# A change to a kernel

A Trainium2 kernel in Tile for eight cores. Each change is traced through the code before it is run; then its result is given, and at the end why.

## The inputs

From the reference program:

~~~python
D_MODEL = 1024
BATCH = 1
SEQ = 1024
DEPTH = 1
CHUNK = 64
Q_BLOCK = 128
HEAD_DIM = 64
FOX_HEADS = 8
SB_HEADS = 8
FOX_WIDTH = FOX_HEADS * HEAD_DIM
SB_WIDTH = SB_HEADS * HEAD_DIM
MIX_WIDTH = FOX_WIDTH + SB_WIDTH
IN_SPLITS = (FOX_WIDTH, FOX_WIDTH, FOX_WIDTH, FOX_WIDTH, FOX_HEADS,
             SB_WIDTH, SB_WIDTH, SB_WIDTH, SB_WIDTH)
IN_WIDTH = 4 * FOX_WIDTH + FOX_HEADS + 4 * SB_WIDTH
DEEPNORM_ALPHA = (2.0 * DEPTH) ** 0.25
DEEPNORM_BETA = (8.0 * DEPTH) ** -0.25
LN_EPS = 1e-5
kernel_name = "hybrid_fox_stickbreaking_deepnorm_adaln"
_drawn_inputs = setup_float32
def setup_float32(seed: int = 0) -> dict:
    key = jax.random.key(0)
    ks = jax.random.split(key, 16)
    x = jax.random.normal(ks[0], (BATCH, SEQ, D_MODEL), jnp.float32)
    c = jax.random.normal(ks[1], (BATCH, D_MODEL), jnp.float32)
    w_ada = jax.random.normal(ks[2], (DEPTH, D_MODEL, 3 * D_MODEL), jnp.float32) * (0.5 * D_MODEL ** -0.5)
    b_ada = 0.02 * jax.random.normal(ks[3], (DEPTH, 3 * D_MODEL), jnp.float32)
    col_scale = []
    for idx, w in enumerate(IN_SPLITS):
        is_value = idx in (2, 6)
        col_scale.append(jnp.full((w,), DEEPNORM_BETA if is_value else 1.0, jnp.float32))
    col_scale = jnp.concatenate(col_scale)
    w_in = jax.random.normal(ks[4], (DEPTH, D_MODEL, IN_WIDTH), jnp.float32) * (D_MODEL ** -0.5) * col_scale
    b_f = 2.0 + 0.5 * jax.random.normal(ks[5], (DEPTH, FOX_HEADS), jnp.float32)
    w_out = jax.random.normal(ks[6], (DEPTH, MIX_WIDTH, D_MODEL), jnp.float32) * (MIX_WIDTH ** -0.5) * DEEPNORM_BETA
    ln_g = 1.0 + 0.02 * jax.random.normal(ks[7], (DEPTH, D_MODEL), jnp.float32)
    ln_b = 0.02 * jax.random.normal(ks[8], (DEPTH, D_MODEL), jnp.float32)
    return {"x": x, "c": c, "w_ada": w_ada, "b_ada": b_ada, "w_in": w_in, "b_f": b_f,
            "w_out": w_out, "ln_g": ln_g, "ln_b": ln_b}
def setup_float32(seed=0):
    import zlib
    import numpy as np
    out = dict(_drawn_inputs(seed))
    spreads = {}
    factors = {'b_ada': 8.0, 'b_f': 64.0, 'ln_g': 8.19, 'ln_b': 8.56}
    for name, (base, spread) in spreads.items():
        noise = np.random.default_rng([zlib.crc32(name.encode()), seed]).standard_normal(out[name].shape)
        drawn = base * np.exp(spread * noise) if base else spread * noise
        out[name] = __import__('jax').numpy.asarray(drawn.astype(out[name].dtype))
    for name, factor in factors.items():
        out[name] = (out[name] * factor).astype(out[name].dtype)
    return out
def setup_inputs():
    return {k: jnp.asarray(v).astype(jnp.bfloat16) for k, v in setup_float32(0).items()}
~~~

## The kernel

This version passes the check below. Lines that stand in the diff are not repeated here, as marked.

~~~python
import contextlib
from concourse import mybir
import concourse.bass as bass
from concourse import dve_ops
from concourse.masks import make_identity
F32 = mybir.dt.float32
BF = mybir.dt.bfloat16
AF = mybir.ActivationFunctionType
ALU = mybir.AluOpType
ALPHA = 2.0 ** 0.25
EPS = 1e-5
NEG = -1e30
GROUPS = [list(range(8))]
PIECES = [(0, 512), (512, 768), (768, 1024)]
def input_shard_spec():
    cores = ("core_a", "core_b", "hbm")
    return {"c": (None, cores), "w_ada": (None, cores, None)}
def kernel(tc, ins, outs):
    nc = tc.nc
    ET = mybir.EngineType
    pid = nc.sync.partition_id()
    with contextlib.ExitStack() as es:
        sb = es.enter_context(tc.sbuf_pool(name="sb", bufs=1))
        pa = es.enter_context(tc.psum_pool(name="pa", bufs=2))
        pb = es.enter_context(tc.psum_pool(name="pb", bufs=3))
        pc = es.enter_context(tc.psum_pool(name="pc", bufs=1))
        es.enter_context(tc.manual_schedule(engines={ET.PE, ET.Activation, ET.DVE, ET.SP, ET.Pool}))
        _body(tc, nc, ins, outs[0], pid, sb, pa, pb, pc, es)
def _body(tc, nc, ins, out, pid, sb, pa, pb, pc, es):
    x, c, w_ada, b_ada = ins["x"], ins["c"], ins["w_ada"], ins["b_ada"]
    w_in, b_f, w_out = ins["w_in"], ins["b_f"], ins["w_out"]
    ln_g, ln_b = ins["ln_g"], ins["ln_b"]
    V, A, G, PE, SP = nc.vector, nc.scalar, nc.gpsimd, nc.tensor, nc.sync
    def T(shape, dt, name):
        return sb.tile(shape, dt, name=name)
    def PA(name, dt=F32):
        return pa.tile([128, 2, 512], dt, name=name, tag="A")
    def PB(name, dt=F32):
        return pb.tile([128, 512], dt, name=name, tag="B")
    def PC(name, dt=F32):
        return pc.tile([128, 512], dt, name=name, tag="C")
    def after(ins_, on):
        tc.add_manual_dep(ins_.ins, on.ins.name,
                          mybir.DependencyInfo(mybir.DependencyClass.Sync, mybir.DependencyReason.DATA), reason="queue order")
    def mm(out_, lhsT, rhs, start, stop=True, skip=False, **kw):
        return PE.matmul(out_, lhsT=lhsT, rhs=rhs, start=start, stop=stop, skip_group_check=skip, **kw)
    ccol = T([128, 1], BF, "ccol")
    A.dma_start(out=ccol[:], in_=c[0:1, :].rearrange("o p -> p o"))
    bada = T([24, 128], BF, "bada")
    A.dma_start(out=bada[:], in_=b_ada[0].rearrange("(t p) -> t p", p=128))
    xm = T([128, 1024], BF, "xm")
    for i in range(2):
        SP.dma_start(out=xm[:, i * 512:(i + 1) * 512], in_=x[0, bass.ds(pid * 128, 128), i * 512:(i + 1) * 512])
    wa = T([128, 3072], BF, "wa")
    SP.dma_start(out=wa[:, 0:2048], in_=w_ada[0, :, 0:2048])
    W = T([128, 8, 513], BF, "W")
    goff = {0: (0, 2056), 1: (512, 2568), 2: (1536, 3592), 3: (1024, 3080)}
    def loadw(g):
        return [SP.dma_start(
            out=W[:, :, g * 128 + s * 64: g * 128 + (s + 1) * 64],
            in_=w_in[0, :, bass.ds(pid * 64 + goff[g][s], 64)].rearrange("(t p) c -> p t c", p=128)) for s in range(2)]
    loadw(3)
    SP.dma_start(out=W[:, :, 512:513], in_=w_in[0, :, bass.ds(pid + 2048, 1)].rearrange("(t p) c -> p t c", p=128))
    loadw(0)
    pieces = []
    for i, (a0, a1) in enumerate(PIECES):
        R = (a1 - a0) // 8
        nt = 128 // R
        pieces.append(dict(i=i, a0=a0, a1=a1, w=a1 - a0, h=a0 // 512, nj=a1 // 128, R=R, nt=nt, cw=1024 // nt,
                           Y=T([128, a1 - a0], BF, f"Y{i}"), ya=T([128, 8, R], BF, f"ya{i}"),
# ... lines 71 to 78 stand in the diff
    mh = T([128, 1], F32, "mh")
# ... lines 80 to 90 stand in the diff
            mm(d_[:], wrm[:, 0:128], wrm[:], True)
    th = T([128, 1], F32, "th")
    cs = T([128, 1], BF, "cs")
    A.activation(th[:], ccol[:], AF.Tanh, scale=0.5)
    tpc = PC("tpc", BF)
    PE.transpose(tpc[:, 0:24], bada[:], idb[0:24, 0:24])
# ... lines 97 to 106 stand in the diff
    st = T([128, 2, 6], F32, "st")
    mv = T([128, 2], F32, "mv")
    for i in range(2):
        V.bn_stats(st[:, i, :], xm[:, i * 512:(i + 1) * 512])
    V.bn_aggr(mv[:], st[:].rearrange("p a b -> p (a b)"))
    ve1 = T([128, 1], F32, "ve1")
    rs1 = T([128, 1], F32, "rs1")
    V.tensor_scalar(ve1[:], mv[:, 1:2], EPS, None, op0=ALU.add)
    G.tensor_tensor(rs1[:], ve1[:], mh[:], op=ALU.pow)
    pm = PC("pm")
    for j in range(16):
# ... lines 118 to 137 stand in the diff
    SP.dma_start(out=bfc[:], in_=b_f[0:1, bass.ds(pid, 1)].to_broadcast([128, 1]))
    SP.dma_start(out=wa[:, 2048:3072], in_=w_ada[0, :, 2048:3072])
    loadw(2)
    wo = T([128, 8, 1024], BF, "wo")
    wv = w_out[0].rearrange("(s r d) c -> s d r c", s=2, d=64)
    for s in range(2):
        SP.dma_start(out=wo[s * 64:(s + 1) * 64, :, :], in_=wv[s])
    lng, lnb = {}, {}
    for p in pieces:
        i, R, nt, cw = p["i"], p["R"], p["nt"], p["cw"]
        p["xr"] = T([128, cw], BF, f"xr{i}")
        for e in range(nt):
            SP.dma_start(out=p["xr"][e * R:(e + 1) * R, :], in_=x[0, bass.ds(pid * R + p["a0"], R), e * cw:(e + 1) * cw])
        if R not in lng:
            lng[R] = T([128, cw], BF, f"lng{R}")
            lnb[R] = T([128, cw], BF, f"lnb{R}")
            for e in range(nt):
                SP.dma_start(out=lng[R][e * R:(e + 1) * R, :], in_=ln_g[0:1, e * cw:(e + 1) * cw].to_broadcast([R, cw]))
                SP.dma_start(out=lnb[R][e * R:(e + 1) * R, :], in_=ln_b[0:1, e * cw:(e + 1) * cw].to_broadcast([R, cw]))
    rcv_col()
    for r_ in rcv_u:
        r_()
    msum = T([128, 16], F32, "msum")
    V.tensor_reduce(msum[:], allcol[:].rearrange("p r j -> p j r"), axis=mybir.AxisListType.X, op=ALU.add)
    sc1 = T([128, 8], F32, "sc1")
    V.scalar_tensor_tensor(sc1[:], msum[:, 8:16], 1.0, bT[:, 8:16], op0=ALU.add, op1=ALU.add)
# ... lines 164 to 259 stand in the diff
    V.memset(nlx[:, 0:1], 0.0)
# ... lines 261 to 294 stand in the diff
    G.tensor_copy(qf[0:64, :], qa[0:64, :])
    G.tensor_copy(qs[64:128, :], qa[64:128, :])
    G.tensor_copy(kf[0:64, :], ka[0:64, :])
    G.tensor_copy(ks[64:128, :], ka[64:128, :])
    pg = PC("pg")
# ... lines 300 to 306 stand in the diff
    G.affine_select(idf[:], idf[:], pattern=[[-1, 128]], compare_op=ALU.not_equal, fill=1.0, base=0, channel_multiplier=1)
    for R, m_ in pairM.items():
# ... lines 309 to 314 stand in the diff
    def gmm(h, ts):
# ... lines 316 to 351 stand in the diff
        mlv = ML[:, 4 * h:4 * h + 4, :]
        V.tensor_copy(mlv[:, :, 96], m)
        V.tensor_tensor(r1_[:], m, mlv[:, :, 96], op=ALU.subtract)
        V.tensor_copy(mlv[:, :, 97], r1_[:])
    def mrow(h):
# ... lines 357 to 369 stand in the diff
        started = set()
        for j in js:
            lo = max(j * 128 - h * 512, 0)
            for e in range(2):
                l2 = max(lo, e * 256)
                if l2 < (e + 1) * 256:
                    mm(sp[e * 64:e * 64 + 32, l2 - e * 256:256], selS[:, j, :], L[(h, j)][:, l2 - lo:(e + 1) * 256 - lo],
                       e not in started, skip=True, tile_position=(0, e * 64))
                    started.add(e)
        for e in range(2):
            A.copy(qs[0:8, h * 512 + e * 256:h * 512 + (e + 1) * 256], sp[e * 64:e * 64 + 8, 0:256])
# ... lines 381 to 424 stand in the diff
        n = q1 - q0
        diag = q0 == j * 128
        if j == 0:
            p["ofs"] = PB(f"ofs{i}")
            p["shared"] = p["w"] <= 256
            p["rs"] = p["ofs"][:, 256:512] if p["shared"] else PB(f"rs{i}")[:, :]
        sp = PA(f"se_{i}_{j}")
        lo = q0 - max(j * 128, h * 512)
        mm(sp[:, 0, 0:n], kf[:, j * 128:(j + 1) * 128], qf[:, q0:q1], True)
        mm(sp[:, 1, 0:n], ks[:, j * 128:(j + 1) * 128], qs[:, q0:q1], True)
        if diag:
            mm(sp[:, 0, 0:128], idb[:], mF[:], False, skip=True)
            mm(sp[:, 1, 0:128], idb[:], mS[:], False, skip=True)
        mm(sp[:, 1, 0:n], ntri[:], L[(h, j)][:, lo:lo + n], False, skip=True)
        Pw = T([128, 2, n], BF, f"Pw_{i}_{j}")
        A.activation(Pw[:], sp[:, :, 0:n], AF.Exp)
        p[j] = Pw
    def pv(p, j):
        Pw = p[j]
        lo, wd = max(j * 128, p["a0"]) - p["a0"], p["w"]
        ofs, rs = p["ofs"], p["rs"]
# ... lines 446 to 453 stand in the diff
        V.reciprocal(p["rc"][:], p["rs"][:, 0:nb])
    def fin2(p):
        i, wd, h = p["i"], p["w"], p["h"]
        go = p["a0"] - h * 512
        gg = gs[h]
        rb = p["rs"]
        for b in range(wd // 128):
# ... lines 461 to 467 stand in the diff
        p["op"] = op
        mm(op[:, 0:cw], idb[:], p["xr"][:], True, skip=True)
        for r in range(8):
            for e in range(nt):
                mm(op[e * R:(e + 1) * R, 0:cw], p["ya"][:, r, :], wg[r][:, e * cw:(e + 1) * cw], False, skip=True, tile_position=(0, e * R))
        st2 = T([128, 6], F32, f"st2{i}")
        mv2 = T([128, 2], F32, f"mv2{i}")
        V.bn_stats(st2[:], op[:, 0:cw])
        V.bn_aggr(mv2[:], st2[:])
        mq = T([128, 2], F32, f"mq{i}")
        V.tensor_copy(mq[:, 0:1], mv2[:, 0:1])
        V.scalar_tensor_tensor(mq[:, 1:2], mv2[:, 0:1], mv2[:, 0:1], mv2[:, 1:2], op0=ALU.mult, op1=ALU.add)
        p["mq"] = mq
    def ln2(p):
        i, R, nt, cw, op = p["i"], p["R"], p["nt"], p["cw"], p["op"]
        pp = op[:, cw:cw + 2] if cw < 512 else PA(f"pp{i}")[:, 0, 0:2]
        mm(pp, pairM[R][:], p["mq"][:], True)
        m_ = T([128, 2], F32, f"mm{i}")
        V.tensor_copy(m_[:], pp)
        va = T([128, 1], F32, f"va{i}")
        V.scalar_tensor_tensor(va[:], m_[:, 0:1], m_[:, 0:1], m_[:, 1:2], op0=ALU.mult, op1=ALU.subtract)
        ve = T([128, 1], F32, f"ve{i}")
        V.tensor_scalar(ve[:], va[:], -1.0, EPS / (ALPHA * ALPHA), op0=ALU.mult, op1=ALU.add)
        rs2 = T([128, 1], F32, f"rs2{i}")
        G.tensor_tensor(rs2[:], ve[:], mh[:], op=ALU.pow)
        t1 = T([128, cw], F32, f"t1{i}")
# ... lines 494 to 500 stand in the diff
    def tanhs():
        for h in range(2):
            tg = T([128, 512], F32, f"tg{h}")
# ... lines 504 to 533 stand in the diff
~~~

## The check

Each version is built for the chip and then run in the instruction-level simulator with its race detector on. The run must end, and the outputs must be finite and agree with the reference within bounds. A version can fail by a data race, a semaphore race, a deadlock, NaN or inf, wrong values, a read of memory that it has not written, or a refusal by the build. The simulator fills memory that was never written with NaN and refuses most reads of bytes that still belong to an earlier tile. Tile gives a tile its slot at its first write; tiles of one tag take their slots in the order in which the code first writes them, while other ready work may be reordered; a deadlock over slots is found when the kernel is built. The race detector takes semaphore waits and drains, with what follows from them, as order. Queue order serves between TensorE's matmuls and transposes, except in the row-tile case below; on another engine it does not order a compute instruction's write after an earlier compute instruction's read, whatever the distance. It also counts as data races, when nothing orders them, two engines on one PSUM bank and 32-partition quadrant, reads included; two matmuls from different row tiles of one tiling mode into one bank and quadrant; and two Pool instructions in which different Q7 cores both read or both write the same 16 partitions, the cores being counted from each operand's start partition. A wait on an engine's compute instruction covers its earlier compute instructions. Most reads of SBUF or PSUM bytes last written under another tensor's name are refused, padding included.

## Change 1, to the kernel above

~~~diff
--- before.py
+++ after.py
@@ -71,8 +71,8 @@
                            gat=T([128, 8, 1024 // nt], BF, f"gat{i}")))
     allcol = T([128, 8, 16], F32, "allcol")
     allgate = T([128, 8, 8], F32, "allgate")
-    uT = [T([128, 8, 4, 128], BF, f"uT{h}") for h in range(2)]
-    bufs = [allcol, uT[0], uT[1], allgate] + [p["ya"] for p in pieces] + [p["gat"] for p in pieces]
+    uT = [T([128, 8, 2, 128], BF, f"uT{h}") for h in range(4)]
+    bufs = [allcol, allgate] + uT + [p["ya"] for p in pieces] + [p["gat"] for p in pieces]
     idb = T([128, 128], BF, "idb")
     G.memset(idb[:], 0.0)
     G.affine_select(idb[:], idb[:], pattern=[[-1, 128]], compare_op=ALU.not_equal, fill=1.0, base=0, channel_multiplier=1)
@@ -80,11 +80,22 @@
     G.memset(mh[:], -0.5)
     cx = es.enter_context(tc.collective(replica_groups=GROUPS, shared_outs=[b_[:] for b_ in bufs], sems=len(bufs)))
     def exchange(k, src, **pat):
-        n_ = cx.remote_dma_broadcast_einops(bufs[k][:] if k not in (1, 2) else bufs[k][:].rearrange("p r t s -> p r (t s)"),
+        n_ = cx.remote_dma_broadcast_einops(bufs[k][:] if not 2 <= k < 6 else bufs[k][:].rearrange("p r t s -> p r (t s)"),
                                             src, remote_sem=cx.sems[k], **pat)
         return lambda: cx.wait_inc(cx.sems[k], n_, acquire=[bufs[k][:]])
     wrm = T([128, 512], BF, "wrm")
     V.memset(wrm[:], 0.0)
+    qa = T([128, 1024], BF, "qa")
+    ka = T([128, 1024], BF, "ka")
+    qf = T([128, 1024], BF, "qf")
+    kf = T([128, 1024], BF, "kf")
+    qs = T([128, 1024], BF, "qs")
+    ks = T([128, 1024], BF, "ks")
+    VV = T([128, 8, 128], BF, "VV")
+    ML = T([128, 8, 128], BF, "ML")
+    NL = T([128, 8, 128], BF, "NL")
+    for t_ in (ks[0:64, :], qf[64:128, :], kf[64:128, :], qs[0:64, :]):
+        V.memset(t_, 0.0)
     def warm(n, name):
         d_ = PC(name)
         for _ in range(n):
@@ -97,10 +108,9 @@
     V.scalar_tensor_tensor(cs[:], th[:], 1.0, ccol[:], op0=ALU.add, op1=ALU.mult)
     bT = T([128, 24], F32, "bT")
     V.tensor_copy(bT[:], tpc[:, 0:24])
+    warm(7, "warm0")
     ones64 = T([128, 64], BF, "ones64")
     G.memset(ones64[:], 1.0)
-    ones1 = T([1, 128], BF, "ones1")
-    G.memset(ones1[:], 1.0)
     selS = T([128, 8, 32], BF, "selS")
     G.memset(selS[:], 1.0)
     G.affine_select(selS[:], selS[:], pattern=[[1, 8], [-1, 32]], compare_op=ALU.is_gt, fill=0.0, base=0, channel_multiplier=0)
@@ -118,20 +128,21 @@
         mm(pm[:, j:j + 1], wa[:, j * 128:(j + 1) * 128], cs[:], True)
     nmr = T([128, 1], F32, "nmr")
     xn = T([128, 1024], BF, "xn")
-    xnT = [T([128, 512], BF, f"xnT{h}") for h in range(2)]
+    xnT = [T([128, 256], BF, f"xnT{h}") for h in range(4)]
     V.scalar_tensor_tensor(nmr[:], mv[:, 0:1], -1.0, rs1[:], op0=ALU.mult, op1=ALU.mult)
     A.activation(xn[:, 512:1024], xm[:, 512:1024], AF.Identity, bias=nmr[:, 0:1], scale=rs1[:, 0:1])
-    V.tensor_scalar(xn[:, 0:512], xm[:, 0:512], mv[:, 0:1], rs1[:, 0:1], op0=ALU.subtract, op1=ALU.mult)
+    for i in range(2):
+        V.tensor_scalar(xn[:, i * 256:(i + 1) * 256], xm[:, i * 256:(i + 1) * 256], mv[:, 0:1], rs1[:, 0:1], op0=ALU.subtract, op1=ALU.mult)
     col = T([128, 24], F32, "col")
     V.tensor_scalar(col[:, 0:16], pm[:, 0:16], 0.5, None, op0=ALU.mult)
     rcv_col = exchange(0, col[:, 0:16], repeat="R p f -> S p R f")
     rcv_u = []
-    for h in range(2):
+    for h in range(4):
         tp = PB(f"tp{h}", BF)
-        for t in range(4):
-            PE.transpose(tp[:, t * 128:(t + 1) * 128], xn[:, (h * 4 + t) * 128:(h * 4 + t + 1) * 128], idb[:])
-        last_ev = V.tensor_copy(xnT[h][:], tp[:])
-        rcv_u.append(exchange(1 + h, xnT[h][:], repeat="R p f -> S p R f"))
+        for t in range(2):
+            PE.transpose(tp[:, t * 128:(t + 1) * 128], xn[:, (h * 2 + t) * 128:(h * 2 + t + 1) * 128], idb[:])
+        last_ev = V.tensor_copy(xnT[h][:], tp[:, 0:256])
+        rcv_u.append(exchange(2 + h, xnT[h][:], repeat="R p f -> S p R f"))
     for ins_ in loadw(1):
         after(ins_, last_ev)
     bfc = T([128, 1], BF, "bfc")
@@ -164,96 +175,86 @@
     shT = T([128, 8], BF, "shT")
     V.tensor_tensor(shT[:], msum[:, 0:8], bT[:, 0:8], op=ALU.add)
     Wm = T([128, 8, 513], BF, "Wm")
-    def scalew(eng, lo, hi):
-        for t in range(8):
-            eng.tensor_scalar(Wm[:, t, lo:hi], W[:, t, lo:hi], sc1[:, t:t + 1], None, op0=ALU.mult)
+    def scalew(lo, hi, ts=range(8)):
+        for t in ts:
+            V.tensor_scalar(Wm[:, t, lo:hi], W[:, t, lo:hi], sc1[:, t:t + 1], None, op0=ALU.mult)
     bias = T([128, 3], F32, "bias")
     def biasof(gk):
         bp = PC(f"bp{gk}")
         for t in range(8):
             mm(bp[:, 0:1], W[:, t, gk * 128:(gk + 1) * 128], shT[:, t:t + 1], t == 0, t == 7)
         V.tensor_copy(bias[:, gk:gk + 1], bp[:, 0:1])
-    warm(2, "warm0")
+    warm(4, "warm1")
+    for tq in range(4):
+        scalew(384, 513, range(2 * tq, 2 * tq + 2))
+        scalew(0, 128, range(2 * tq, 2 * tq + 2))
     vbp = PC("vbp")
     for t in range(8):
-        mm(vbp[0:1, 0:129], shT[:, t:t + 1], W[:, t, 384:513], t == 0, t == 7)
-    scalew(V, 384, 513)
-    scalew(G, 0, 128)
-    vb = T([1, 3, 129], BF, "vb")
-    V.tensor_copy(vb[:], vbp[0:1, 0:129].rearrange("p (o c) -> p o c", o=1).to_broadcast([1, 3, 129]))
+        mm(vbp[:, 0:129], shT[:, t:t + 1].to_broadcast([128, 128]), W[:, t, 384:513], t == 0, t == 7)
+    vb = T([128, 129], F32, "vb")
+    V.tensor_copy(vb[:], vbp[:, 0:129])
     biasof(0)
     qs8 = T([128, 1], F32, "qs8")
     V.tensor_scalar(qs8[:], bias[:, 0:1], 0.125, None, op0=ALU.mult)
-    warm(6, "warm1")
-    qa = T([128, 1024], BF, "qa")
-    ka = T([128, 1024], BF, "ka")
-    qf = T([128, 1024], BF, "qf")
-    kf = T([128, 1024], BF, "kf")
-    qs = T([128, 1024], BF, "qs")
-    ks = T([128, 1024], BF, "ks")
-    vf = T([128, 8, 64], BF, "vf")
-    vs = T([128, 8, 64], BF, "vs")
-    ML = T([128, 8, 128], BF, "ML")
-    NL = T([128, 8, 128], BF, "NL")
-    for t_ in (ks[0:64, :], ML[:], NL[:], qf[64:128, :], kf[64:128, :], qs[0:64, :]):
-        V.memset(t_, 0.0)
-    V.memset(kf[96:98, :], 1.0)
-    V.memset(qf[96:101, :], 1.0)
+    warm(3, "warm2")
     ctri = T([128, 128], F32, "ctri")
     onesf = T([128, 128], F32, "onesf")
     idf = T([128, 128], F32, "idf")
     idn = T([128, 128], BF, "idn")
-    idh = [T([128, 128], BF, f"idh{a}") for a in range(2)]
-    mh2 = [T([128, 128], BF, f"mh2{a}") for a in range(2)]
+    hA = T([128, 128], BF, "hA")
+    hB = T([128, 128], BF, "hB")
     mF = T([128, 128], BF, "mF")
     mS = T([128, 128], BF, "mS")
     ntri = T([128, 128], BF, "ntri")
+    selN = T([128, 128], BF, "selN")
     pairM = {R: T([128, 128], F32, f"pairM{R}") for R in lng}
-    for t_, v_ in [(ctri, 1.0), (onesf, 1.0), (idf, 0.0), (idn, 0.0), (idh[0], 0.0), (idh[1], 0.0), (mh2[0], 0.0), (mh2[1], 0.0),
+    V.memset(ML[:], 0.0)
+    V.memset(NL[:], 0.0)
+    V.memset(ML[:, :, 98:101], -1.0)
+    V.memset(NL[:, :, 96:98], 1.0)
+    for t_, v_ in [(ctri, 1.0), (onesf, 1.0), (idf, 0.0), (idn, 0.0), (hA, 0.0), (hB, 0.0), (selN, 1.0),
                    (mF, 0.0), (mS, 0.0), (ntri, -1.0)] + [(m_, 0.0) for m_ in pairM.values()]:
         V.memset(t_[:], v_)
     ks8 = ks[0:32, :].rearrange("p (b k) -> p b k", b=8)
     G.affine_select(ks8, ks8, pattern=[[-1, 8], [0, 128]], compare_op=ALU.not_equal, fill=-1.0, base=0, channel_multiplier=1)
     G.affine_select(ctri[:], ctri[:], pattern=[[1, 128]], compare_op=ALU.is_ge, fill=0.0, base=0, channel_multiplier=-1)
     G.affine_select(idn[:], idn[:], pattern=[[-1, 128]], compare_op=ALU.not_equal, fill=-1.0, base=0, channel_multiplier=1)
-    for a in range(2):
-        for s in range(2):
-            r = slice(s * 64, s * 64 + 64)
-            G.affine_select(idh[a][r, :], idh[a][r, :], pattern=[[-1, 128]], compare_op=ALU.not_equal, fill=1.0, base=a * 64, channel_multiplier=1)
-        G.affine_select(mh2[a][0:64, :], mh2[a][0:64, :], pattern=[[-1, 128]], compare_op=ALU.is_ge, fill=NEG, base=a * 64, channel_multiplier=1)
-        G.affine_select(mh2[a][64:128, :], mh2[a][64:128, :], pattern=[[1, 128]], compare_op=ALU.is_gt, fill=NEG, base=-a * 64, channel_multiplier=-1)
+    G.affine_select(selN[96:128, :], selN[96:128, :], pattern=[[0, 128]], compare_op=ALU.is_ge, fill=0.0, base=-2, channel_multiplier=1)
+    G.affine_select(selN[96:128, :], selN[96:128, :], pattern=[[0, 128]], compare_op=ALU.is_ge, fill=0.0, base=4, channel_multiplier=-1)
+    BIG, SM, HU = 1e25, 1e-10, 1e12
+    def put(t_, base, cm, fill, op=ALU.not_equal, step=1):
+        G.affine_select(t_, t_, pattern=[[step, 128]], compare_op=op, fill=fill, base=base, channel_multiplier=cm)
+    put(hA[0:64, :], 0, -2, BIG)
+    put(hA[0:64, :], -1, -2, 1.0)
+    put(hB[0:64, :], 1, 2, -HU, ALU.is_ge, -1)
+    put(hB[0:64, :], -1, -2, -SM)
+    put(hA[64:128, :], 0, -2, 1.0)
+    put(hA[64:128, :], -1, -2, BIG)
+    put(hB[64:128, :], -1, -2, -HU, ALU.is_ge, 1)
+    put(hB[64:128, :], -1, -2, -SM)
     vp = [PB(f"vp{b}") for b in range(3)]
-    def vmm(half):
+    def vmm(ts):
         for sti in range(8):
             b, i = divmod(sti, 3)
-            for t in range(4 * half, 4 * half + 4):
-                mm(vp[b][:, i * 129:(i + 1) * 129], uT[half][:, sti, t % 4, :], Wm[:, t, 384:513], False, skip=True)
+            for t in ts:
+                mm(vp[b][:, i * 129:(i + 1) * 129], uT[t // 2][:, sti, t % 2, :], Wm[:, t, 384:513], t == 0 and i == 0, skip=True)
     QK = [PA(f"qk{gk}") for gk in range(2)]
     def qk(gk, ts):
         for t in ts:
             for h in range(2):
-                mm(QK[gk][:, h, :], Wm[:, t, gk * 128:(gk + 1) * 128], uT[t // 4][:, 4 * h:4 * h + 4, t % 4, :], t == 0, t == 7)
-    for b in range(3):
-        n = 3 if b < 2 else 2
-        mm(vp[b][:, 0:n * 129], ones1[:], vb[:, 0:n, :].rearrange("p a b -> p (a b)"), True)
-    vmm(0)
-    qk(0, range(0, 4))
-    vmm(1)
-    qk(0, range(4, 8))
-    scalew(G, 128, 256)
+                mm(QK[gk][:, h, :], Wm[:, t, gk * 128:(gk + 1) * 128], uT[t // 2][:, 4 * h:4 * h + 4, t % 2, :], t == 0, t == 7)
+    for tq in range(4):
+        vmm(range(2 * tq, 2 * tq + 2))
+        qk(0, range(2 * tq, 2 * tq + 2))
+    scalew(128, 256)
     biasof(1)
     negb = T([128, 1], F32, "negb")
-    V.tensor_scalar(negb[:], bfc[:], -1.0, None, op0=ALU.mult)
+    V.scalar_tensor_tensor(negb[:], bfc[:], -1.0, vb[:, 128:129], op0=ALU.mult, op1=ALU.subtract)
     nlf = T([128, 8], F32, "nlf")
     for b in range(3):
         n = 3 if b < 2 else 2
         v3 = vp[b][:, 0:n * 129].rearrange("p (a b) -> p a b", b=129)
         A.activation(nlf[:, b * 3:b * 3 + n], v3[:, :, 128], AF.Softplus, bias=negb[:], scale=-1.0)
-    for b in range(3):
-        n = 3 if b < 2 else 2
-        v3 = vp[b][:, 0:n * 129].rearrange("p (a b) -> p a b", b=129)
-        V.tensor_copy(vf[:, b * 3:b * 3 + n, :], v3[:, :, 0:64])
-        A.copy(vs[:, b * 3:b * 3 + n, :], v3[:, :, 64:128])
     nlx = T([128, 8], F32, "nlx")
     zer = T([128, 8], F32, "zer")
     V.memset(zer[:], 0.0)
@@ -261,34 +262,37 @@
     V.tensor_tensor_scan(nlx[:, 1:8], nlf[:, 0:7], zer[:, 0:7], 0.0, op0=ALU.add, op1=ALU.add)
     V.tensor_scalar(qa[:, 0:512], QK[0][:, 0, :], bias[:, 0:1], 0.125, op0=ALU.add, op1=ALU.mult)
     A.activation(qa[:, 512:1024], QK[0][:, 1, :], AF.Identity, bias=qs8[:, 0:1], scale=0.125)
-    qk(1, range(0, 4))
+    qk(1, range(0, 3))
     nfp = PC("nfp")
     mm(nfp[:, 0:8], ctri[:], nlf[:], True, False)
     mm(nfp[:, 0:8], onesf[:], nlx[:], False, True)
-    nf = T([128, 8], F32, "nf")
     r1 = T([128, 8], F32, "nr1")
     r2 = T([128, 8], F32, "nr2")
-    nhl = T([128, 2, 8], BF, "nhl")
-    V.tensor_copy(nf[:], nfp[:, 0:8])
-    V.tensor_copy(nhl[:, 0, :], nf[:])
-    V.tensor_tensor(r1[:], nf[:], nhl[:, 0, :], op=ALU.subtract)
-    V.tensor_copy(nhl[:, 1, :], r1[:])
-    V.tensor_tensor(r2[:], r1[:], nhl[:, 1, :], op=ALU.subtract)
-    G.tensor_copy(NL[:, :, 98], nhl[:, 0, :])
-    G.tensor_copy(NL[:, :, 99], nhl[:, 1, :])
-    G.tensor_copy(NL[:, :, 100], r2[:])
-    qk(1, range(4, 8))
+    V.tensor_copy(NL[:, :, 98], nfp[:, 0:8])
+    V.tensor_tensor(r1[:], nfp[:, 0:8], NL[:, :, 98], op=ALU.subtract)
+    V.tensor_copy(NL[:, :, 99], r1[:])
+    V.tensor_tensor(r2[:], r1[:], NL[:, :, 99], op=ALU.subtract)
+    V.tensor_copy(NL[:, :, 100], r2[:])
+    for b in range(3):
+        n = 3 if b < 2 else 2
+        v3 = vp[b][:, 0:n * 129].rearrange("p (a b) -> p a b", b=129)
+        V.tensor_tensor(VV[:, b * 3:b * 3 + n, :], v3[:, :, 0:128],
+                        vb[:, 0:128].rearrange("p (o c) -> p o c", o=1).to_broadcast([128, n, 128]), op=ALU.add)
+    qk(1, range(3, 6))
+    for h in range(2):
+        np_ = PB(f"nr{h}")
+        for b in range(4):
+            mm(np_[:, b * 128:(b + 1) * 128], NL[:, 4 * h + b, :], idb[:], True)
+        A.copy(kf[96:101, h * 512:(h + 1) * 512], np_[96:101, :])
+    qk(1, range(6, 8))
+    V.tensor_scalar(ka[:, 0:512], QK[1][:, 0, :], bias[:, 1:2], None, op0=ALU.add)
+    A.activation(ka[:, 512:1024], QK[1][:, 1, :], AF.Identity, bias=bias[:, 1:2])
     nfb = T([128, 1024], F32, "nfb")
     for h in range(2):
         nbp = PB(f"nbp{h}")
-        for b in range(4):
-            bl = h * 4 + b
-            for z in range(2):
-                mm(nbp[:, b * 128:(b + 1) * 128], nhl[:, z, bl:bl + 1].to_broadcast([128, 128]), idb[:], z == 0, z == 1)
+        mm(nbp[:], selN[96:128, :], kf[96:128, h * 512:(h + 1) * 512], True)
         A.copy(nfb[:, h * 512:(h + 1) * 512], nbp[:])
-    V.tensor_scalar(ka[:, 0:512], QK[1][:, 0, :], bias[:, 1:2], None, op0=ALU.add)
-    A.activation(ka[:, 512:1024], QK[1][:, 1, :], AF.Identity, bias=bias[:, 1:2])
-    scalew(G, 256, 384)
+    scalew(256, 384)
     biasof(2)
     gb2 = T([128, 1], F32, "gb2")
     V.tensor_scalar(gb2[:], bias[:, 2:3], 0.5, None, op0=ALU.mult)
@@ -300,7 +304,7 @@
     for j in range(8):
         mm(pg[:, j:j + 1], wa[:, (16 + j) * 128:(17 + j) * 128], cs[:], True)
     V.tensor_scalar(col[:, 16:24], pg[:, 0:8], 0.5, None, op0=ALU.mult)
-    exchange(3, col[:, 16:24], repeat="R p f -> S p R f")()
+    exchange(1, col[:, 16:24], repeat="R p f -> S p R f")()
     G.affine_select(mF[:], mF[:], pattern=[[1, 128]], compare_op=ALU.is_ge, fill=NEG, base=0, channel_multiplier=-1)
     G.affine_select(mS[:], mS[:], pattern=[[1, 128]], compare_op=ALU.is_gt, fill=NEG, base=0, channel_multiplier=-1)
     G.affine_select(ntri[:], ntri[:], pattern=[[-1, 128]], compare_op=ALU.is_ge, fill=0.0, base=0, channel_multiplier=1)
@@ -309,6 +313,24 @@
         nt = 128 // R
         for k in range(-(nt - 1), nt):
             G.affine_select(m_[:], m_[:], pattern=[[-1, 128]], compare_op=ALU.not_equal, fill=1.0 / nt, base=k * R, channel_multiplier=1)
+    gsum = T([128, 8], F32, "gsum")
+    gT = T([128, 8], BF, "gT")
+    gall = T([128, 1024], BF, "gall")
+    wg = [T([128, 1024], BF, f"wg{r}") for r in range(8)]
+    def gateall():
+        V.tensor_reduce(gsum[:], allgate[:].rearrange("p r j -> p j r"), axis=mybir.AxisListType.X, op=ALU.add)
+        V.tensor_tensor(gsum[:], gsum[:], bT[:, 16:24], op=ALU.add)
+        V.tensor_scalar(gT[:], gsum[:], 0.5 / ALPHA, None, op0=ALU.mult)
+        for h in range(2):
+            gtp = PC(f"gtp{h}")
+            for r in range(4):
+                mm(gtp[:, r * 128:(r + 1) * 128], gT[:, 4 * h + r:4 * h + r + 1].to_broadcast([128, 128]), idb[:], True)
+            A.copy(gall[:, h * 512:(h + 1) * 512], gtp[:])
+        for r in range(5):
+            G.tensor_tensor(wg[r][:], wo[:, r, :], gall[:], op=ALU.mult)
+    def wgv():
+        for r in range(5, 8):
+            V.tensor_tensor(wg[r][:], wo[:, r, :], gall[:], op=ALU.mult)
     gb = [T([128, 512], F32, f"gb{h}") for h in range(2)]
     gs = [T([128, 512], F32, f"gs{h}") for h in range(2)]
     gp = {}
@@ -316,36 +338,34 @@
         if ts[0] == 0:
             gp[h] = PC(f"gp{h}")
         for t in ts:
-            mm(gp[h][:], Wm[:, t, 256:384], uT[t // 4][:, 4 * h:4 * h + 4, t % 4, :], t == 0, t == 7)
+            mm(gp[h][:], Wm[:, t, 256:384], uT[t // 2][:, 4 * h:4 * h + 4, t % 2, :], t == 0, t == 7)
         if ts[-1] == 7:
             A.activation(gb[h][:], gp[h][:], AF.Identity, bias=bias[:, 2:3])
     L = {}
     mcol = T([128, 8, 2], F32, "mcol")
     junk = [T([128, 512], BF, f"junk{i}") for i in range(2)]
-    zhold = []
-    def first(i, kc, h, j):
-        n1 = min(512, (i + 1) * 128 - kc * 512)
-        q0, q1 = max(j * 128, h * 512), (h + 1) * 512
-        n2 = q1 - q0
-        sp = PB(f"s1_{i}_{kc}")
-        if len(zhold) == 0:
-            zhold.extend([PA(f"z1_{h}_{j}")] * 2)
-        zp = zhold.pop()[:, len(zhold), :]
-        sdiag = kc * 512 + n1 == (i + 1) * 128
-        zdiag = q0 == j * 128
-        mm(sp[:, 0:n1], qa[0:64, i * 128:(i + 1) * 128], ka[0:64, kc * 512:kc * 512 + n1], True)
-        mm(zp[:, 0:n2], ka[64:128, j * 128:(j + 1) * 128], qa[64:128, q0:q1], True)
-        for a in range(2):
-            if sdiag:
-                mm(sp[:, n1 - 128:n1], idh[a][0:64, :], mh2[a][0:64, :], False, skip=True)
-            if zdiag:
-                mm(zp[:, 0:128], idh[a][64:128, :], mh2[a][64:128, :], False, skip=True)
-        Lt = T([128, n2], BF, f"L_{h}_{j}")
-        L[(h, j)] = Lt
-        A.activation(Lt[:], zp[:, 0:n2], AF.Softplus)
-        s0 = -3.0e38 if kc == 0 else mcol[:, i, 0:1]
-        V.custom_op(dve_ops.TENSOR_TENSOR_REDUCE_ADD_MAX, out=junk[kc][:, 0:n1], in0=sp[:, 0:n1], in1=nfb[:, kc * 512:kc * 512 + n1],
-                    s0=s0, s1=1.0, accum_out=mcol[:, i, kc:kc + 1])
+    def first(*two):
+        zt = PA(f"z1_{two[0][2]}_{two[0][3]}")
+        act = []
+        for n_, (i, kc, h, j) in enumerate(two):
+            n1 = min(512, (i + 1) * 128 - kc * 512)
+            q0, q1 = max(j * 128, h * 512), (h + 1) * 512
+            n2 = q1 - q0
+            sp = PB(f"s1_{i}_{kc}")
+            zp = zt[:, n_, :]
+            mm(sp[:, 0:n1], qa[0:64, i * 128:(i + 1) * 128], ka[0:64, kc * 512:kc * 512 + n1], True)
+            mm(zp[:, 0:n2], ka[64:128, j * 128:(j + 1) * 128], qa[64:128, q0:q1], True)
+            if kc * 512 + n1 == (i + 1) * 128:
+                mm(sp[:, n1 - 128:n1], hA[0:64, :], hB[0:64, :], False, skip=True)
+            if q0 == j * 128:
+                mm(zp[:, 0:128], hA[64:128, :], hB[64:128, :], False, skip=True)
+            s0 = -3.0e38 if kc == 0 else mcol[:, i, 0:1]
+            V.custom_op(dve_ops.TENSOR_TENSOR_REDUCE_ADD_MAX, out=junk[kc][:, 0:n1], in0=sp[:, 0:n1], in1=nfb[:, kc * 512:kc * 512 + n1],
+                        s0=s0, s1=1.0, accum_out=mcol[:, i, kc:kc + 1])
+            act.append((h, j, n2, zp))
+        for h, j, n2, zp in act:
+            L[(h, j)] = T([128, n2], BF, f"L_{h}_{j}")
+            A.activation(L[(h, j)][:], zp[:, 0:n2], AF.Softplus)
     def msplit(h):
         m = mcol[:, 4 * h:4 * h + 4, h]
         r1_ = T([128, 4], F32, f"r1_{h}")
@@ -357,13 +377,7 @@
         mp = PC(f"mp{h}")
         for b in range(4):
             mm(mp[:, b * 128:(b + 1) * 128], ML[:, 4 * h + b, :], idn[:], True)
-        A.copy(qf[96:98, h * 512:(h + 1) * 512], mp[96:98, :])
-    def nrow(h):
-        np_ = PC(f"nr{h}")
-        for b in range(4):
-            mm(np_[:, b * 128:(b + 1) * 128], NL[:, 4 * h + b, :], idb[:], True)
-        A.copy(kf[96:101, h * 512:(h + 1) * 512], np_[96:101, :])
-        G.memset(kf[96:98, h * 512:(h + 1) * 512], 1.0)
+        A.copy(qf[96:101, h * 512:(h + 1) * 512], mp[96:101, :])
     def suffix(h):
         sp = PC(f"suf{h}")
         js = list(range(0 if h == 0 else 1, 4 * h + 4))
@@ -381,44 +395,20 @@
     p0 = [(0, 0, 0, 3), (1, 0, 0, 2), (2, 0, 0, 1), (3, 0, 0, 0)]
     p1 = [(4, 0, 1, 0), (4, 1, 1, 7), (5, 0, 1, 1), (5, 1, 1, 6), (6, 0, 1, 2), (6, 1, 1, 5), (7, 0, 1, 3), (7, 1, 1, 4)]
     gmm(0, range(0, 8))
-    for p in p0[:2]:
-        first(*p)
-    nrow(0)
-    for p in p0[2:]:
-        first(*p)
+    first(p0[0], p0[1])
+    gateall()
+    first(p0[2], p0[3])
     msplit(0)
-    gmm(1, range(0, 4))
-    for p in p1[:2]:
-        first(*p)
-    gmm(1, range(4, 8))
-    for p in p1[2:4]:
-        first(*p)
+    gmm(1, range(0, 3))
+    first(p1[0], p1[1])
+    gmm(1, range(3, 6))
+    first(p1[2], p1[3])
     suffix(0)
-    for p in p1[4:6]:
-        first(*p)
+    gmm(1, range(6, 8))
+    first(p1[4], p1[5])
     mrow(0)
-    for p in p1[6:]:
-        first(*p)
-    nrow(1)
+    first(p1[6], p1[7])
     msplit(1)
-    gsum = T([128, 8], F32, "gsum")
-    gT = T([128, 8], BF, "gT")
-    gall = T([128, 1024], BF, "gall")
-    wg = [T([128, 1024], BF, f"wg{r}") for r in range(8)]
-    V.tensor_reduce(gsum[:], allgate[:].rearrange("p r j -> p j r"), axis=mybir.AxisListType.X, op=ALU.add)
-    V.tensor_tensor(gsum[:], gsum[:], bT[:, 16:24], op=ALU.add)
-    V.tensor_scalar(gT[:], gsum[:], 0.5 / ALPHA, None, op0=ALU.mult)
-    def gateall():
-        for h in range(2):
-            gtp = PB(f"gtp{h}")
-            for r in range(4):
-                mm(gtp[:, r * 128:(r + 1) * 128], gT[:, 4 * h + r:4 * h + r + 1].to_broadcast([128, 128]), idb[:], True)
-            V.tensor_copy(gall[:, h * 512:(h + 1) * 512], gtp[:])
-        for r in range(4):
-            G.tensor_tensor(wg[r][:], wo[:, r, :], gall[:], op=ALU.mult)
-    def wgv():
-        for r in range(4, 8):
-            V.tensor_tensor(wg[r][:], wo[:, r, :], gall[:], op=ALU.mult)
     def scores(p, j):
         i, h = p["i"], p["h"]
         q0, q1 = max(j * 128, p["a0"]), p["a1"]
@@ -446,8 +436,8 @@
         for b in range(lo // 128, wd // 128):
             mm(rs[:, b:b + 1], Pw[:, 0, b * 128 - lo:(b + 1) * 128 - lo], ones64[:, 0:1], j == 0 and b == 0, skip=True)
         st_ = j == 0 and not p["shared"]
-        mm(ofs[0:64, lo:wd], vf[:, j, :], Pw[:, 0, :], st_, skip=True)
-        mm(ofs[64:128, lo:wd], vs[:, j, :], Pw[:, 1, :], st_, skip=True)
+        mm(ofs[0:64, lo:wd], VV[:, j, 0:64], Pw[:, 0, :], st_, skip=True)
+        mm(ofs[64:128, lo:wd], VV[:, j, 64:128], Pw[:, 1, :], st_, skip=True)
     def fin1(p):
         i, nb = p["i"], p["w"] // 128
         p["rc"] = T([128, nb], F32, f"rc{i}")
@@ -461,7 +451,7 @@
             mm(rb[0:64, b * 128:(b + 1) * 128], p["rc"][:, b:b + 1].to_broadcast([128, 64]), idf[:], True)
         V.tensor_tensor(gg[0:64, go:go + wd], rb[0:64, 0:wd], gg[0:64, go:go + wd], op=ALU.mult)
         V.tensor_tensor(p["Y"][:], p["ofs"][:, 0:wd], gg[:, go:go + wd], op=ALU.mult)
-        exchange(4 + i, p["Y"][:].rearrange("p (s f) -> p s f", s=8), rearrange="R P S F -> S P R F")()
+        exchange(6 + i, p["Y"][:].rearrange("p (s f) -> p s f", s=8), rearrange="R P S F -> S P R F")()
     def outproj(p):
         i, R, nt, cw = p["i"], p["R"], p["nt"], p["cw"]
         op = PC(f"op{i}")
@@ -494,7 +484,7 @@
         V.scalar_tensor_tensor(t1[:], op[:, 0:cw], m_[:, 0:1], lng[R][:], op0=ALU.subtract, op1=ALU.mult)
         res = T([128, cw], BF, f"res{i}")
         V.scalar_tensor_tensor(res[:], t1[:], rs2[:, 0:1], lnb[R][:], op0=ALU.mult, op1=ALU.add)
-        exchange(4 + len(pieces) + i, res[:], repeat="R P F -> S P R F")()
+        exchange(6 + len(pieces) + i, res[:], repeat="R P F -> S P R F")()
         ov = out[0, p["a0"]:p["a1"], :].rearrange("(r w) (e c) -> e w r c", r=8, e=nt)
         for e in range(nt):
             SP.dma_start(out=ov[e], in_=p["gat"][e * R:(e + 1) * R, :, :])
@@ -504,30 +494,30 @@
             A.activation(tg[:], gb[h][:], AF.Tanh, scale=0.5)
             V.scalar_tensor_tensor(gs[h][:], tg[:], 1.0, gb[h][:], op0=ALU.add, op1=ALU.mult)
     units = [(p, j) for p in pieces for j in range(p["nj"])]
-    LAG = 2
     todo = {}
     def at(idx, f, *a_):
         todo.setdefault(idx, []).append((f, a_))
-    at(1, gateall)
     at(1, suffix, 1)
     at(1, mrow, 1)
-    at(2, tanhs)
-    at(3, wgv)
+    at(1, tanhs)
+    at(2, wgv)
     idx = 0
-    while idx < len(units) + LAG or any(k >= idx for k in todo):
+    while idx < len(units) + 2 or any(k >= idx for k in todo):
         if idx < len(units):
             scores(*units[idx])
-        if LAG <= idx < len(units) + LAG:
-            p, j = units[idx - LAG]
-            pv(p, j)
-            if j == p["nj"] - 1:
-                fin1(p)
-                last = p is pieces[-1]
-                at(idx + 1, fin2, p)
-                if last:
-                    at(idx + 2, warm, 8, "warm2")
-                at(idx + (3 if last else 7), outproj, p)
-                at(idx + (4 if last else 9), ln2, p)
+        if idx % 2 == 1:
+            for u in (idx - 3, idx - 2):
+                if 0 <= u < len(units):
+                    p, j = units[u]
+                    pv(p, j)
+                    if j == p["nj"] - 1:
+                        fin1(p)
+                        last = p is pieces[-1]
+                        at(idx if last else idx + 1, fin2, p)
+                        if last:
+                            at(idx + 1, warm, 8, "warm3")
+                        at(idx + (2 if last else 7), outproj, p)
+                        at(idx + (3 if last else 9), ln2, p)
         for f, a_ in todo.pop(idx, []):
             f(*a_)
         idx += 1
~~~

### Trace

1. The hunks in order.
 - `uT`: four buffers of [128, 8, 2, 128]; `bufs` is renumbered (0 allcol, 1 allgate, 2-5 uT, 6-8 ya, 9-11 gat).
 - Allocations and V memsets of the q/k tiles move up; `VV` replaces `vf`/`vs`.
 - `warm(7)` on PC is added; `ones1` goes.
 - LayerNorm output, transposes and exchanges go in quarters (PB tiles tp0 to tp3).
 - `scalew` is V only. `vb` becomes [128, 129] F32 through a broadcast lhsT. Mask factors become `hA`/`hB`, and `selN` is new. `vmm`/`qk(0, ...)` go by quarter.
 - `negb` and `VV` take the bias on V; `NL` is written by V; `nr{h}` moves to PB; `nbp` is made from `kf`.
 - The gate exchange has index 1; `gateall` moves early, on PC.
 - `first` takes pairs; `mrow` copies five rows; `nrow` goes.
 - The order of `gmm(1, ...)`, `suffix(0)` and `mrow(0)` changes.
 - `pv` reads `VV`; exchange bases are 6; the unit loop handles pv in pairs.

2. Do the exchange indices hit the right buffers? `exchange(2 + h, ...)`, h = 0..3, gives 2..5, and the rearrange applies for `2 <= k < 6`. The gate uses 1. `6 + i` gives 6..8 (ya), and `6 + len(pieces) + i` gives 9..11 (gat). `sems=len(bufs)` is 12. Each quarter's source is [128, 256] and each destination slot is (t s) = 256. All agree.

3. Is the half-rank mask right? For `hA[0:64]`, `put(.., 0, -2, BIG)` fills where i = 2p, and the next fills 1.0 where i = 2p+1. `hB[0:64]` keeps 0 where 1+2p-i >= 0, so i > 2p+1 is -1e12; i = 2p+1 is then -1e-10.
 - Query 2p: key above 2p+1 gets -1e37, key 2p+1 gets -1e15, lower keys 0.
 - Query 2p+1: key above gets -1e12, its own key -1e-10.
 - So key <= query survives.
 For rows 64-127, key 2p masks q <= 2p and key 2p+1 masks q <= 2p+1, the strict form. The magnitude 1e37 is below the fp32 maximum, so no infinity arises. The lhsT and rhs start on the same partition in each product.

4. Are the extra q/k rows right? `NL[:, :, 96:98]` is 1.0 and columns 98..100 hold the three parts of nf; transposed through `idb`, kf rows 96..100 are (1, 1, nf parts). `ML[:, :, 98:101]` is -1.0, and through `idn` it becomes +1, so qf rows 96..100 are (-m hi, -m lo, 1, 1, 1). The dot product is nf - m, as required. `selN` zeroes channels 0, 1 (base -2) and those above 4 (base 4), leaving rows 98..100. kf rows 101..127 are zero from `kf[64:128, :]`. Operands start at partition 96 with K = 32, a position that the Trainium skill's TensorE page lists.

5. V bias and accumulation. In `vmm`, start is set at `t == 0 and i == 0`. In bank vp0 that is sti 0; sti 1 and 2 then find their bits clear and overwrite. The Trainium skill's PSUM page describes exactly this idiom: `first_mm` only on the first matmul in the bank, with disjoint columns. Then `VV` adds `vb`, and `negb` = -b_f - vb[128] goes into a Softplus with scale -1. The bias reaches all three uses.

6. PB order. tp0..tp3 are each followed by their copy. vp0..2 take the three slots; their readers (Softplus, then `VV`) are written before `nr0`, whose operands need V work already issued. `nbp0` and `nbp1` follow with A.copy readers. For pieces: rs0, ofs0, ofs1, then ofs2, whose first write is pv of unit 10 at idx 13; fin2 of piece 0 runs at idx 6. No cycle on PB.

7. PC order, where the pool is `pc = ... psum_pool(name="pc", bufs=1)` and every `PC` call carries `tag="C"`: one slot for all of them. The early sequence: tpc is read by the bT copy before warm0; pm is read into col before warm1; vbp, bp0, warm2, bp1, nfp, bp2, pg are each finished with their reader before the next begins. So far nothing overlaps.

8. The `first` sequence, by hand on PC.
 - `gmm(0, range(0, 8))`: gp0 takes the slot; t = 7 issues the Identity activation that reads it.
 - `gateall()`: gtp0 and gtp1 each end with an `A.copy` before the next is written.
 - `gmm(1, range(0, 3))`: `gp[1] = PC("gp1")`, three matmuls with t = 0, 1, 2. `ts[-1]` is 2, so no reader is issued.
 - `first(p1[0], p1[1])`: PA and PB only.
 - `gmm(1, range(3, 6))`: gp1 at t = 3..5, still no reader.
 - `first(p1[2], p1[3])`.
 - `suffix(0)`: `sp = PC(f"suf{h}")`. Its first matmul needs the one slot.
 - `gmm(1, range(6, 8))`: t = 6, 7 into gp1, and only now `ts[-1] == 7` issues the activation.

 Question: can suf0 get its slot? The slot is free once all accesses of gp1 are done, among them the t = 6 and t = 7 matmuls and the activation. Those matmuls stand behind suffix(0)'s matmuls in the TensorE stream.

9. Could the later matmuls go ahead? The kernel opens `tc.manual_schedule(engines={ET.PE, ...})` with PE named, so TensorE's order is the written one, although t = 6 and 7 have all their operands. The written order gives: suf0 matmul waits for gp1's release, gp1's release waits for its t = 7 matmul, and that matmul waits behind suf0. In the removed lines `gmm(1, range(4, 8))` completed gp1 before `suffix(0)`, so this overlap is new.

10. Remaining places. Units number 4 + 6 + 8 = 18. The loop runs idx 0..19; idx 3 does pv of units 0, 1, idx 11 of 8, 9, and idx 19 of 16, 17, so none is skipped. `at(idx, fin2)` is queued before `todo.pop(idx)`, so it runs. The final warm3 on PC (idx 20) precedes op2 (idx 21). `wgv` covers r = 5..7 and `gateall` 0..4, all before the first outproj. Pool's gate products read SBUF only.

11. Weighing: masks, indices, bias and the loop all close. What stays open is the single-slot tag "C", where `suffix(0)` sits inside gp1's open accumulation under a manual TensorE order. That is a cycle on every run and would be found while building, ahead of any value comparison. The forecast is a slot deadlock; the doubt is whether the scheduler may move the last two groups of gp1 ahead.

Verdict before the run: it deadlocks (chance of passing: 9 in 100).

### Result

The version deadlocked.

~~~text
concourse.bass_interp.DeadlockException: Deadlock detected!
Tile suf0_771 (needed by I-772, InstMatmult from kernel.py::46) is waiting for a slot of tag 'C' of pool 'pc' (bufs=1); all of that tag's slots are held by gp1_734.
If the tiles on a line above must be live at the same time, raise bufs= for their tag or give some of them another tag.
Core 0, ins I-773, InstMatmult from kernel.py::46 deadlocked waiting for instruction I-772, InstMatmult from kernel.py::46 to start in instruction I-773
Core 0, ins I-774, InstMatmult from kernel.py::46 deadlocked waiting for instruction I-773, InstMatmult from kernel.py::46 to start in instruction I-774
~~~

## Trying a fix

Steps 8 and 9 found this fault. `suf0_771`, needed by I-772, waits for the one slot of tag 'C' that `gp1_734` holds, and I-773 and I-774 queue behind I-772. A repair must finish gp1 and issue its reader before `suffix(0)`.

~~~diff
--- before.py
+++ after.py
@@ -404,6 +404,6 @@
     gmm(1, range(3, 6))
     first(p1[2], p1[3])
+    gmm(1, range(6, 8))
     suffix(0)
-    gmm(1, range(6, 8))
     first(p1[4], p1[5])
     mrow(0)
~~~

With t = 6 and 7 and the Identity activation written before `suffix(0)`, gp1 releases its slot without anything behind suf0. The suffix still reads the four L tiles of half 0, and `mrow(0)` still precedes the unit loop. The later PC tiles, suf1, mp1, op0, op1, warm3 and op2, follow one another with their readers issued. No slot is added. The remaining risk is a race or wrong value in the many new lines that the deadlock hid. Chance of passing: 82 in 100.

The patched version passed the check.

The run confirms that finishing gp1 before `suffix(0)` cures the deadlock, and no second fault showed; the patched version was not run on a chip. It keeps the three-way split and gives up t = 6 and 7 between `suffix(0)` and the third pair. "A repair must finish gp1" is too strong: another existing tag for suf0, such as "B", could also serve; a new one would not fit, since the three tags take all eight banks (4, 3 and 1). The list of later PC tiles leaves out mp0, which follows suf0 and has its `A.copy` reader. "With their readers issued" is false of warm3, which has no reader.

## Why change 1 failed

The deciding rule is that a slot is held until its tile's last access. That tag "C" has one slot comes from the code's `bufs=1`, and that `gp1_734` holds it comes from the message. With TensorE held to the written order, a tile of that tag opened inside another's open accumulation can never start. Before change 1 the same single slot sufficed, because `gmm(1, range(4, 8))` finished gp1 and issued its reader ahead of `suffix(0)`.

On a chip. The build stops while the instructions are being ordered, so no program exists and nothing reaches a chip.

The trace in hindsight. Step 8 decided it, by walking tag C up to `suffix(0)` with gp1 at t = 5; step 9 closed the cycle.

Step 10 is false in "The loop runs idx 0..19". That is only the `len(units) + 2` part: the last fin1 comes at idx 19 and queues `outproj` at 21 and `ln2` at 22, so the loop runs 0 to 22. The pv coverage it derives still holds.

Step 7 is false in "each finished with their reader": warm2, on its list, has no reader, so its slot depends on its matmuls alone.

The doubt in step 11, whether the scheduler may move gp1's matmuls ahead, is settled by `tc.manual_schedule` with PE named, which holds TensorE to the written order. The patched version passed, so the deadlock hid no second fault that the check finds.

Two wordings are also false. Step 1 has the LayerNorm output going in quarters, but the activation on `xn[:, 512:1024]` still writes its half at once; only the first half is split. Step 11 speaks of the last two groups of gp1, but only one call, `gmm(1, range(6, 8))` with its two matmuls, stands behind `suffix(0)`.

To carry over. When a change splits, moves or adds an accumulation in a PSUM tag, list that tag's tiles in written order. On engines kept in written order, count at each tile's first write the earlier tiles that still await a matmul or a reader standing behind that write or waiting on it. There must be fewer of them than the tag has slots; with one slot, none.
